# A change to a kernel

A Trainium2 kernel in Tile for eight cores. Each change is traced through the code before it is run; then its result is given, and at the end why.

## The inputs

From the reference program:

~~~python
D_MODEL = 1024
BATCH = 1
SEQ = 128
DEPTH = 2
DEC_BATCH = 1
DEC_SEQ = 512
PAST_LEN = 128
GRID_W = 64
HEAD_DIM = 64
N_HEADS = 8
N_KV_HEADS = 2
ATTN_WIDTH = N_HEADS * HEAD_DIM
KV_WIDTH = N_KV_HEADS * HEAD_DIM
POOL_WIDTH = D_MODEL - ATTN_WIDTH
POOL_WINDOWS = (2, 4, 8, 16)
N_POOL_GROUPS = 4
POOL_GROUP_DIM = POOL_WIDTH // N_POOL_GROUPS
IN_WIDTH = ATTN_WIDTH + 2 * KV_WIDTH + POOL_WIDTH
D_FF = 2816
CONV_WIDTH = 3
Q_BLOCK = 128
ROPE_THETA = 10000.0
EPS = 1e-6
N_MOD = 6
kernel_name = 'hybrid_attn_pool_diffusion_trunk'
_drawn_inputs = setup_float32
def setup_float32(seed: int = 0) -> dict:
    key = jax.random.key(0)
    ks = jax.random.split(key, 24)
    nrm = jax.random.normal
    f32 = jnp.float32
    d = D_MODEL
    return {
        'x_prompt': nrm(ks[0], (BATCH, SEQ, d), f32),
        'x_sample': nrm(ks[1], (DEC_BATCH, DEC_SEQ, d), f32),
        'cache_k': nrm(ks[2], (DEC_BATCH, DEPTH, PAST_LEN, N_KV_HEADS, HEAD_DIM), f32),
        'cache_v': nrm(ks[3], (DEC_BATCH, DEPTH, PAST_LEN, N_KV_HEADS, HEAD_DIM), f32),
        'c': nrm(ks[4], (DEC_BATCH, d), f32),
        'c_ctx': nrm(ks[5], (d,), f32),
        'w_mod': nrm(ks[6], (DEPTH, d, N_MOD * d), f32) * (0.5 * d ** -0.5),
        'b_mod': nrm(ks[7], (DEPTH, N_MOD * d), f32) * 0.01,
        'norm1_g': 1.0 + 0.05 * nrm(ks[8], (DEPTH, d), f32),
        'w_in': nrm(ks[9], (DEPTH, d, IN_WIDTH), f32) * d ** -0.5,
        'q_norm_g': 1.0 + 0.05 * nrm(ks[10], (DEPTH, HEAD_DIM), f32),
        'k_norm_g': 1.0 + 0.05 * nrm(ks[11], (DEPTH, HEAD_DIM), f32),
        'w_pool': nrm(ks[12], (DEPTH, N_POOL_GROUPS, POOL_GROUP_DIM, POOL_GROUP_DIM), f32) * POOL_GROUP_DIM ** -0.5,
        'pool_scale': 1.0 + 0.05 * nrm(ks[13], (DEPTH, POOL_WIDTH), f32),
        'w_out': nrm(ks[14], (DEPTH, d, d), f32) * d ** -0.5,
        'norm2_g': 1.0 + 0.05 * nrm(ks[15], (DEPTH, d), f32),
        'w_up': nrm(ks[16], (DEPTH, d, 2 * D_FF), f32) * d ** -0.5,
        'conv_w': nrm(ks[17], (DEPTH, CONV_WIDTH, 2 * D_FF), f32) * CONV_WIDTH ** -0.5,
        'conv_b': nrm(ks[18], (DEPTH, 2 * D_FF), f32) * 0.01,
        'w_down': nrm(ks[19], (DEPTH, D_FF, d), f32) * D_FF ** -0.5,
        'final_norm_g': 1.0 + 0.05 * nrm(ks[20], (d,), f32),
    }
def setup_float32(seed=0):
    import zlib
    import numpy as np
    out = dict(_drawn_inputs(seed))
    spreads = {}
    factors = {'cache_k': 8.0,
     'cache_v': 6.665,
     'b_mod': 3.696,
     'q_norm_g': 8.0,
     'pool_scale': 3.926,
     'conv_b': 8.0}
    for name, (base, spread) in spreads.items():
        noise = np.random.default_rng([zlib.crc32(name.encode()), seed]).standard_normal(out[name].shape)
        drawn = base * np.exp(spread * noise) if base else spread * noise
        out[name] = __import__('jax').numpy.asarray(drawn.astype(out[name].dtype))
    for name, factor in factors.items():
        out[name] = (out[name] * factor).astype(out[name].dtype)
    return out
def setup_inputs():
    return {k: jnp.asarray(v).astype(jnp.bfloat16) for k, v in setup_float32(0).items()}
~~~

## The kernel

This version passes the check below. Parts that the changes do not touch are left out, as marked.

~~~python
import numpy as np
from concourse import mybir
import concourse.bass as bass
BF = mybir.dt.bfloat16
F32 = mybir.dt.float32
HF = mybir.dt.float16
AF = mybir.ActivationFunctionType
OP = mybir.AluOpType
AX = mybir.AxisListType
PSUM = bass.MemoryType.PSUM
F32R = mybir.dt.float32r
EPS = 1e-6
NT = 640
CH = [(0, 256, 0), (256, 256, 0), (512, 128, 1)]
GROUPS = [list(range(8))]
MW = [128, 128, 96]
def input_shard_spec():
    eight = ("core_a", "core_b", "hbm")
    return {
        "x_sample": (None, None, eight),
        "x_prompt": (None, None, eight),
        "c": (None, eight),
        "c_ctx": (eight,),
        "w_mod": (None, eight, None),
        "norm1_g": (None, eight),
        "norm2_g": (None, eight),
        "final_norm_g": (eight,),
        "w_out": (None, None, eight),
        "w_down": (None, eight, None),
        "cache_k": (None, None, None, "core_a", None),
        "cache_v": (None, None, None, "core_a", None),
    }
def _tables():
# ... lines 34 to 52 left out
    cos, sin = np.cos(ang), np.sin(ang)
    pb = np.zeros((4, 128, 6, 128), np.float32)
    def band(w, L):
        m = np.zeros((L, L), np.float32)
        for q in range(L):
            lo, hi = max(q - w // 2, 0), min(q + (w - w // 2), L)
            m[lo:hi, q] = 1.0 / (hi - lo)
            m[q, q] -= 1.0
        return m
    for gi, w in enumerate((2, 4, 8, 16)):
        m = band(w, 512)
        pb[gi, :, 0] = m[0:128, 0:128]
        pb[gi, :, 1] = m[128:256, 128:256]
        pb[gi, :, 2] = m[384:512, 384:512]
        pb[gi, :, 3] = m[0:128, 128:256]
        pb[gi, :, 4] = m[256:384, 128:256]
        pb[gi, :, 5] = band(w, 128)
    small = np.concatenate([ident, blk, perm], axis=1)
    trig = np.concatenate([cos, sin], axis=1)
    return small.astype(bf), trig.astype(np.float16), pb.reshape(512, 768).astype(np.float16)
class _InOrder:
    def __init__(self, tc, engine):
        self._tc, self._engine = tc, engine
    def __getattr__(self, name):
        call = getattr(self._engine, name)
        def run(*args, **kw):
            return self._tc.keep_in_program_order(call(*args, **kw))
        return run
def kernel(tc, ins, outs):
    nc = tc.nc
    V, S, T = (_InOrder(tc, e) for e in (nc.vector, nc.scalar, nc.tensor))
    G, SP = _InOrder(tc, nc.gpsimd), nc.sync
# ... lines 85 to 93 left out
    with es:
        cp = es.enter_context(tc.tile_pool(name="const", bufs=1))
        wp = es.enter_context(tc.tile_pool(name="work", bufs=2))
        pm = es.enter_context(tc.tile_pool(name="pm", bufs=4, space=PSUM))
        ps2 = es.enter_context(tc.tile_pool(name="ps2", bufs=1, space=PSUM))
        wide = [ps2.tile([128, 1024], F32, name=f"wide{i}") for i in range(2)]
        turn = [0]
        def ct(shape, dt, name, tag=None):
            return cp.tile(shape, dt, name=name, tag=tag or name)
        def table(name):
            S.preload_act_table_set(name)
        def tab(inst):
            return inst
        def scoped(label):
            def deco(fn):
                def run(*a):
                    tag = "_".join(str(v) for v in a if isinstance(v, int))
                    with nc.named_scope(f"{label}_{tag}"):
                        return fn(*a)
                return run
            return deco
        chain = {"after": None, "prev": [], "depth": 2}
        sync = mybir.DependencyInfo(mybir.DependencyClass.Sync, mybir.DependencyReason.DATA)
        def load(out, in_):
            d = SP.dma_start(out=out, in_=in_)
            if chain["after"] is not None:
                tc.add_manual_dep(d.ins, chain["after"].ins.name, sync, reason="later load")
                depth = chain["depth"]
                if len(chain["prev"]) >= depth:
                    tc.add_manual_dep(d.ins, chain["prev"][-depth].ins.name, sync, reason="few loads in flight")
                chain["prev"].append(d)
# ... lines 125 to 132 left out
        SP.dma_start(out=xown[:, 4, :], in_=ins["x_prompt"][0])
        wmod = [ct([128, 6144], BF, "wmod0", "wmod"), None]
        def load_wmod(l, j0, j1):
            load(out=wmod[l][:, j0 * 1024:j1 * 1024], in_=ins["w_mod"][l][:, j0 * 1024:j1 * 1024])
# ... lines 137 to 145 left out
        win = [ct([128, 8, 512], BF, "win0")]
# ... lines 147 to 160 left out
        def load_qk(l):
            w = ins["w_in"][l].rearrange("(k p) f -> p k f", p=128)
            load(out=win[l][:, :, 0:64], in_=w[:, :, bass.ds(pid * 64, 64)])
            load(out=win[l][:, :, 64:128], in_=w[:, :, bass.ds(kvh * 64 + 512, 64)])
        def load_vu(l):
            w = ins["w_in"][l].rearrange("(k p) f -> p k f", p=128)
            load(out=win[l][:, :, 128:192], in_=w[:, :, bass.ds(kvh * 64 + 640, 64)])
            load(out=win[l][:, :, 192:256], in_=w[:, :, bass.ds(pid * 64 + 768, 64)])
        def load_kv_all(l):
            w = ins["w_in"][l].rearrange("(k p) f -> p k f", p=128)
            load(out=win[l][:, :, 256:512], in_=w[:, :, 512:768])
        def load_out(l):
            w = ins["w_out"][l]
            load(out=wo1[l][64:128, :, :], in_=w[0:512, :].rearrange("(r c) n -> c r n", c=64))
            load(out=wo2[l][:], in_=w[512:1024, :].rearrange("(g d) n -> d g n", d=128))
            load(out=wpl[l][:], in_=ins["w_pool"][l].rearrange("g c d -> c g d"))
        def load_up(l):
            w = ins["w_up"][l].rearrange("(k p) f -> p k f", p=128)
            for h in range(2):
                for k in (0, 4):
                    load(out=wup[l][:, k:k + 4, h * 352:h * 352 + 352], in_=w[:, k:k + 4, bass.ds(pid * 352 + h * 2816, 352)])
        def load_down(l):
            load(out=wdn[l][:, 0:2, :], in_=ins["w_down"][l, 0:256, :].rearrange("(k p) f -> p k f", p=128))
            load(out=wdn[l][0:96, 2, :], in_=ins["w_down"][l, 256:352, :])
# ... lines 185 to 190 left out
        def load_rest(l):
            load_kv_all(l)
# ... lines 193 to 201 left out
        X = ct([128, NT], F32, "X")
# ... lines 203 to 207 left out
        Z = [ct([128, 514], HF, f"Z{m}") for m in range(6)]
        Zp = [ct([128, 130], HF, f"Zp{m}") for m in range(6)]
        def init_rest():
            G.memset(ones_r[:], 1.0)
            for l in range(2):
                G.memset(bup[l][:], 0.0)
            G.memset(cw[:], 0.0)
            G.memset(nmp[:], 0.0)
            for m in range(6):
                G.memset(Z[m][:, 0:514:513], 0.0)
                G.memset(Zp[m][:, 0:130:129], 0.0)
        def init_att(E, l):
            E.memset(kT[l][64:65, :], 1.0)
            E.memset(kTp[l][64:65, :], 1.0)
            E.memset(vu[l][:, :, 0:64], 1.0)
            E.memset(vuc_t[:, l, 0:64], 1.0)
        def per_chunk(fn):
            return [fn(ci, c) for ci, c in enumerate(CH)]
        mod_r = [ct([128, 8, 4], F32, "modr0"), ct([128, 8, 8], F32, "modr1"), ct([128, 8, 12], F32, "modr2")]
        mix_r = [per_chunk(lambda ci, c: ct([128, 8, c[1]], HF, f"mixr_{ci}"))] * 2
        ag2_r = [per_chunk(lambda ci, c: ct([128, 8, c[1]], HF, f"ag2r_{ci}"))] * 2
        ag2_q = [per_chunk(lambda ci, c: ct([8, c[1]], F32R, f"ag2q_{ci}"))] * 2
        dn_r = [per_chunk(lambda ci, c: ct([128, 8, c[1]], HF, f"dnr_{ci}"))] * 2
        ag1_q = per_chunk(lambda ci, c: ct([8, c[1]], F32R, f"ag1q_{ci}"))
        fin_b = per_chunk(lambda ci, c: ct([128, 4 * (c[1] // 128) * 130], F32, f"finr_{ci}"))
        ag1_r = [fin_b[ci][:, 0:4 * W].bitcast(HF).rearrange("p (r w) -> p r w", r=8) for ci, (t0, W, s) in enumerate(CH)]
        fin_r = [fin_b[ci][:].rearrange("p (r w) -> p r w", r=8) for ci, (t0, W, s) in enumerate(CH)]
        sh8 = [ct([128, 8, 2], F32, "sh80"), ct([128, 8, 2], F32, "sh81"), ct([128, 8, 8], F32, "sh82")]
        shared = [t[:] for t in mod_r + sh8]
        for grp in (mix_r[0], ag2_r[0], ag2_q[0], dn_r[0], ag1_q, fin_b):
            shared += [t[:] for t in grp]
        cc = es.enter_context(tc.collective(replica_groups=GROUPS, shared_outs=shared, sems=45))
        sems = iter(cc.sems)
        def ag(dst, src):
            sem = next(sems)
            inc = cc.remote_dma_broadcast_einops(dst[:], src, remote_sem=sem, repeat="R p f -> S p R f")
            cc.wait_inc(sem, inc, acquire=[dst[:]])
        def ag_row(dst, src):
            sem = next(sems)
            inc = cc.remote_dma_broadcast_einops(dst[:], src, remote_sem=sem, repeat="R p f -> S (R p) f")
            cc.wait_inc(sem, inc, acquire=[dst[:]])
        def a2a(dst, src):
            sem = next(sems)
            inc = cc.remote_dma_broadcast_einops(dst[:], src, remote_sem=sem, rearrange="R p S f -> S p R f")
            cc.wait_inc(sem, inc, acquire=[dst[:]])
        def mm(out, lhsT, rhs, k, n):
            return T.matmul(out, lhsT, rhs, start=(k == 0), stop=(k == n - 1))
        def bank(name="acc"):
            return pm.tile([128, 512], F32, name=name, tag="acc")
        csil = ct([2, 128], HF, "csil")
        table("silu_and_others")
        tab(S.activation(csil[:], crow[:], AF.Silu))
        table("natural_log_exp_and_others")
        p = bank()
        mm(p[:, 0:2], csil[:], ident[0:2, 0:2], 0, 1)
# ... lines 263 to 267 left out
        def mod_send(l, j0, j1, i):
            n = j1 - j0
            pj = bank()
            for r in range(8):
                for j in range(n):
                    c = (r * n + j) * 2
                    o = (j0 + j) * 1024 + r * 128
                    mm(pj[:, c:c + 2], wmod[l][:, o:o + 128], sT[:], 0, 1)
            ms = wp.tile([128, 8, 12], F32, name="ms", tag="ms")
            last = V.tensor_copy(ms[:, :, 0:2 * n], pj[:, 0:16 * n].rearrange("p (r f) -> p r f", r=8))
            a2a(mod_r[i], ms[:, :, 0:2 * n])
            return last
        @scoped('mod_recv')
        def mod_recv(l, j0, j1, i):
            n = j1 - j0
            red = wp.tile([128, 12], F32, name="red", tag="red")
            V.tensor_reduce(red[:, 0:2 * n], mod_r[i][:].rearrange("p r f -> p f r"), AX.X, OP.add)
            V.tensor_tensor(
                m[l][:, j0:j1, :],
                red[:, 0:2 * n].rearrange("p (j s) -> p j s", s=2),
                ovT[:, 6 * l + j0:6 * l + j1].unsqueeze(2).to_broadcast([128, n, 2]),
                OP.add,
            )
        G1 = [ct([128, 2], F32, f"G1{l}") for l in range(2)]
        G2 = [ct([128, 2], F32, f"G2{l}") for l in range(2)]
        def prep_ov():
            p = bank()
            mm(p[:, 0:19], ov[:], ident[0:19, 0:19], 0, 1)
            V.tensor_copy(ovT[:], p[:, 0:19])
# ... lines 297 to 301 left out
        def prep_att(l):
            V.tensor_scalar(cosg[l][:], trig[:, 0:512], ovT[:, 17 + l:18 + l], None, OP.mult)
            V.tensor_scalar(permg[l][:], perm, ovT[:, 17 + l:18 + l], None, OP.mult)
        @scoped('prep_crk')
        def prep_crk(l):
            p = bank()
            mm(p[0:64, 0:128], crk[l], ident, 0, 1)
            V.tensor_copy(kT[l][0:64, 0:128], p[0:64, 0:128])
        wplT = [None, None]
        wos = [None, None]
        @scoped('prep_pool')
        def prep_pool(l):
            if l == 0:
                p = bank()
                mm(p[:, 0:8], psr[:], ident[0:8, 0:8], 0, 1)
                V.tensor_copy(pscT[:], p[:, 0:8])
            G.tensor_copy(weff[l][64:128, :, :], wo1[l][64:128, :, :])
            wos[l] = wp.tile([128, 4, 128], HF, name="wos", tag="wos", bufs=1)
            for g in range(4):
                G.tensor_scalar(wos[l][:, g, :], wo2[l][:, g, :], pscT[:, 4 * l + g:4 * l + g + 1], None, OP.mult)
        def prep_out(l):
            p = bank()
            for g in range(4):
                mm(p[:, g * 128:(g + 1) * 128], wpl[l][:, g, :], ident, 0, 1)
            wplT[l] = wp.tile([128, 4, 128], HF, name="wplT", tag="wplT", bufs=1)
            S.activation(wplT[l][:].rearrange("p g d -> p (g d)"), p[:], AF.Copy)
            yield
            for hh in range(2):
                p = bank()
                for r in range(4 * hh, 4 * hh + 4):
                    g, half = r // 2, r % 2
                    mm(p[0:64, (r % 4) * 128:(r % 4 + 1) * 128], wplT[l][:, g, half * 64:half * 64 + 64], wos[l][:, g, :], 0, 1)
                dst = weff[l][0:64, 4 * hh:4 * hh + 4, :].rearrange("p r n -> p (r n)")
                if hh == l:
                    S.activation(dst, p[0:64, :], AF.Copy)
                else:
                    V.tensor_copy(dst, p[0:64, :])
            yield
        def mcol(mt):
            return (mt // 3) * 352 + (mt % 3) * 128
        @scoped('prep_cw')
        def prep_cw():
            p = bank()
            for mt in range(6):
                w = MW[mt % 3]
                mm(p[0:w, mt * 8:mt * 8 + 8], cv[:, mcol(mt):mcol(mt) + w], ident[0:8, 0:8], 0, 1)
            pc = p[:, 0:48].rearrange("p (h i e) -> p h i e", h=2, i=3)
            cc = cw[:].rearrange("p (h i) e -> p h i e", h=2)
            V.tensor_copy(cc[:, :, 0:2, :], pc[:, :, 0:2, :])
            V.tensor_copy(cc[0:96, :, 2:3, :], pc[0:96, :, 2:3, :])
        class Stage:
            def __init__(self, label, gen):
                self.label, self.gen = label, gen
            def __call__(self, n=1):
                out = None
                for _ in range(n):
                    with nc.named_scope(self.label):
                        out = next(self.gen)
                return out
            def rest(self):
                with nc.named_scope(self.label):
                    for _ in self.gen:
                        pass
        def stage(label):
            def deco(fn):
                def make(*a):
                    tag = "_".join(str(v) for v in a if isinstance(v, int))
                    return Stage(f"{label}_{tag}", fn(*a))
                return make
            return deco
        bqk = [ct([128, 1], F32, f"bqk{l}") for l in range(2)]
        bvu = [ct([1, 128], HF, f"bvu{l}") for l in range(2)]
# ... lines 374 to 376 left out
        def bias1(l):
            shh = wp.tile([128, 8, 2], HF, name="shh", tag="shh")
            V.tensor_copy(shh[:], sh8[2 * l][:, :, 0:2])
            yield
            p = bank("pb1")
            for k in range(8):
                mm(p[:, 0:1], win[l][:, k, 0:128], shh[:, k, 0:1], k, 8)
            for k in range(8):
                mm(p[0:1, 128:256], shh[:, k, 0:1], win[l][:, k, 128:256], k, 8)
            V.tensor_copy(bqk[l][:], p[:, 0:1])
            V.tensor_copy(bvu[l][:], p[0:1, 128:256])
            yield
        def bias2(l):
            shh = wp.tile([128, 8, 2], HF, name="shh", tag="shh")
            V.tensor_copy(shh[:], sh8[l + 1][:, :, 6 * l:6 * l + 2])
            yield
            p = bank("pb2")
# ... lines 394 to 401 left out
            b = bup[l][:].rearrange("p (m s) -> p m s", s=2)
            V.tensor_tensor(bcv[l][:], b, cw[:, :, 3 * l + 1:3 * l + 2].to_broadcast([128, 6, 2]), OP.mult)
            V.tensor_tensor(bcv[l][:], bcv[l][:], cw[:, :, 6 + l:7 + l].to_broadcast([128, 6, 2]), OP.add)
            yield
        PREP_OUT = stage('prep_out')(prep_out)
        BIAS1 = stage('bias1')(bias1)
        BIAS2 = stage('bias2')(bias2)
        def warm(n):
            for _ in range(n):
                T.matmul(wide[1][:, 768:1024], ident, xown[:, 0:2, :].rearrange("p j f -> p (j f)"), start=True, stop=True)
        @stage('P')
        def P(l, ci, h):
            t0, W, s = CH[ci]
            def vu_tile(j):
                jt = t0 // 128 + j
                p = bank("pvu")
                n = 8 if s else 9
                for k in range(8):
                    mm(p[:, 0:128], h[:, k, j * 128:(j + 1) * 128], win[l][:, k, 128:256], k, n)
                if s == 0:
                    mm(p[:, 0:128], ones_r[:], bvu[l][:], 8, n)
                if s:
                    V.tensor_copy(vu[l][:, jt, 64:192], p[:, 0:128])
                else:
                    S.activation(vu[l][:, jt, 64:192], p[:, 0:128], AF.Copy)
# ... lines 427 to 429 left out
            y = wp.tile([128, W], HF, name="y", tag=f"y{W}")
# ... lines 431 to 434 left out
            sq = wp.tile([128, W], BF, name="sq", tag=f"sq{W}")
            V.tensor_tensor(sq[:], y[:], y[:], OP.mult)
            yield
            vu_tile(0)
# ... lines 439 to 441 left out
            ln = wp.tile([128, W], F32, name="ln", tag=f"ln{W}")
            rs = wp.tile([128, W], HF, name="rs", tag=f"rs{W}")
            S.activation(ln[:], pms[:, 0:W], AF.Ln, bias=eps_t[:])
            S.activation(rs[:], ln[:], AF.Exp, bias=lnb[:], scale=-0.5)
            t1 = wp.tile([128, W], HF, name="t1", tag=f"t1{W}")
            if s == 0:
                prot = bank("prot")
                mm(prot[:, 0:W], permg[l][:], y[:], 0, 1)
                t2 = wp.tile([128, W], HF, name="t2", tag=f"t2{W}")
                V.tensor_tensor(t1[:], y[:], cosg[l][:, t0:t0 + W], OP.mult)
                V.tensor_tensor(t2[:], prot[:, 0:W], trig[:, 512 + t0:512 + t0 + W], OP.mult)
                V.tensor_tensor(t1[:], t1[:], t2[:], OP.add)
                kd = kT[l][0:64, 128 + t0:128 + t0 + W]
            else:
                V.tensor_scalar(t1[:], y[:], ovT[:, 17 + l:18 + l], None, OP.mult)
                kd = kTp[l][0:64, 0:W]
            V.tensor_tensor(kd, t1[64:128, :], rs[64:128, :], OP.mult)
            V.tensor_tensor(qT[l][0:64, t0:t0 + W], t1[0:64, :], rs[0:64, :], OP.mult)
            yield
            if s == 0:
                vu_tile(1)
                yield
            else:
# ... lines 465 to 467 left out
                kv = wp.tile([128, 256], F32, name="kv", tag="kv", bufs=1)
                S.activation(kv[:], p[:, 0:256], AF.Copy)
                yield
                kvo = wp.tile([128, 256], BF, name="kvo", tag="kvo", bufs=1)
                ksq = wp.tile([128, 128], F32, name="ksq", tag="ksq", bufs=1)
                kss = wp.tile([128, 2], F32, name="kss", tag="kss")
# ... lines 474 to 478 left out
                for hh in range(2):
                    V.scalar_tensor_tensor(kvo[:, hh * 64:hh * 64 + 64], kv[:, hh * 64:hh * 64 + 64], kss[:, hh:hh + 1], kgb[l], OP.mult, OP.mult)
                SP.dma_start(out=outs[2][0, l].rearrange("t h d -> t (h d)"), in_=kvo[:, 0:128])
                SP.dma_start(out=outs[3][0, l].rearrange("t h d -> t (h d)"), in_=kvo[:, 128:256])
                yield
        @stage('ATT')
        def ATT(l, ci):
# ... lines 486 to 496 left out
                if nk > 512:
                    T.matmul(sc[:, 512:640], q, keys[0:64, 512:640], start=True, stop=True)
                V.tensor_reduce(nmp[:, jt, 64:65], sc[:, 0:nk], AX.X, OP.max, negate=True)
                yield
            pn = bank("pn")
            for j in range(nq):
                jt = t0 // 128 + j
                T.matmul(pn[0:65, j * 128:(j + 1) * 128], nmp[:, jt, :], ident, start=True, stop=True)
            if ci == 1:
                V.tensor_copy(qT[l][64:65, t0:t0 + W], pn[64:65, 0:W])
            else:
                S.activation(qT[l][64:65, t0:t0 + W], pn[64:65, 0:W], AF.Copy)
            yield
            PT = wp.tile([128, nkt, W], HF, name="PT", tag=f"PT{s}", bufs=2 - s)
            qa = qT[l][0:65, t0:t0 + W]
            for j0 in range(0, nkt, 2):
                n = min(2, nkt - j0)
                p = bank("pst")
                for j in range(j0, j0 + n):
                    T.matmul(p[:, (j - j0) * W:(j - j0 + 1) * W], keys[0:65, j * 128:(j + 1) * 128], qa, start=True, stop=True)
                S.activation(PT[:, j0:j0 + n, :], p[:, 0:n * W].rearrange("p (j w) -> p j w", w=W), AF.Exp)
                yield
            po = bank("po")
            for j in range(nkt):
                if s == 0:
                    vv = vuc[l][:, 0:128] if j == 0 else vu[l][:, j - 1, 0:128]
                else:
                    vv = vu[l][:, 4, 0:128]
                mm(po[:, 0:W], vv, PT[:, j, :], j, nkt)
            ln = wp.tile([128, W], F32, name="aln", tag=f"ln{W}")
            rec = wp.tile([128, W], F32, name="rec", tag=f"rec{W}")
            S.activation(ln[64:128, :], po[0:64, 0:W], AF.Ln)
            S.activation(rec[64:128, :], ln[64:128, :], AF.Exp, scale=-1.0)
            last = V.tensor_tensor(msgs[ci][64:128, :], po[64:128, 0:W], rec[64:128, :], OP.mult)
            ag(mix_r[l][ci], msgs[ci][:])
            yield last
        msgs = [ct([128, W], HF, f"msg{ci}") for ci, (t0, W, s) in enumerate(CH)]
        @stage('POOL')
        def POOL(l, ci):
            t0, W, s = CH[ci]
            pp = bank("pp")
            for j in range(W // 128):
                jt = t0 // 128 + j
                if s:
                    srcs = [(4, 5)]
                else:
                    srcs = [(jt, 0 if jt == 0 else 2 if jt == 3 else 1)]
                    if jt > 0:
                        srcs.append((jt - 1, 3))
                    if jt < 3:
                        srcs.append((jt + 1, 4))
                for i, (sj, b) in enumerate(srcs):
                    mm(pp[0:64, j * 128:(j + 1) * 128], vu[l][:, sj, 128:192], ptab[:, b, :], i, len(srcs))
            if s:
                V.tensor_copy(msgs[ci][0:64, :], pp[0:64, 0:W])
            else:
                S.activation(msgs[ci][0:64, :], pp[0:64, 0:W], AF.Copy)
            yield
        @stage('SQ')
        def SQ(ci, dstq):
            t0, W, s = CH[ci]
            xq = wp.tile([128, W], BF, name="xq", tag=f"xq{W}")
            if s:
                V.tensor_tensor(xq[:], X[:, t0:t0 + W], X[:, t0:t0 + W], OP.mult)
            else:
                S.activation(xq[:], X[:, t0:t0 + W], AF.Square)
            yield
            pq = bank("pq")
            mm(pq[0:1, 0:W], ones_c[:], xq[:], 0, 1)
            qr = wp.tile([1, W], F32R, name="qr", tag=f"qr{W}")
            last = V.tensor_copy(qr[:], pq[0:1, 0:W]) if s else S.activation(qr[:], pq[0:1, 0:W], AF.Copy)
            ag_row(dstq, qr[:])
            yield last
        @stage('XS')
        def XS(ci, Gs, dst):
            t0, W, s = CH[ci]
            hs = wp.tile([128, W], HF, name="hs", tag=f"hs{W}")
            last = V.tensor_scalar(hs[:], X[:, t0:t0 + W], Gs[:, s:s + 1], None, OP.mult)
            ag(dst, hs[:])
            yield last
        @stage('H')
        def H(ci, sh, h, dstq):
            t0, W, s = CH[ci]
            pr = bank("pr")
            mm(pr[:, 0:W], ones8[:], dstq[:], 0, 1)
            ln = wp.tile([128, W], F32, name="rln", tag=f"ln{W}")
            rb = wp.tile([128, W], HF, name="rb", tag=f"rb{W}")
            S.activation(ln[:], pr[:, 0:W], AF.Ln, bias=eps_t[:], scale=1.0 / 1024)
            S.activation(rb[:], ln[:], AF.Exp, scale=-0.5)
            yield
            for a in (0, 2, 4, 6):
                V.tensor_tensor(h[:, a:a + 2, :], h[:, a:a + 2, :], rb[:].unsqueeze(1).to_broadcast([128, 2, W]), OP.mult)
            if sh is not None:
                for k in range(8):
                    V.tensor_scalar(h[:, k, :], h[:, k, :], sh[:, k, 1:2], None, OP.add)
            yield
        @stage('O')
        def O(l, ci):
            t0, W, s = CH[ci]
            p = bank("po2")
            for k in range(8):
                mm(p[:, 0:W], weff[l][:, k, :], mix_r[l][ci][:, k, :], k, 8)
            V.scalar_tensor_tensor(X[:, t0:t0 + W], p[:, 0:W], m[l][:, 2, s:s + 1], X[:, t0:t0 + W], OP.mult, OP.add)
            yield
        A1, A2, B = 0, 1, 2
        C0 = [ct([128, 640], HF, f"C0_{mt}") for mt in range(6)]
        act = [ct([128, NT], HF, f"act{i}") for i in range(3)]
        first_u = []
        @stage('U')
        def U(l, ci):
            t0, W, s = CH[ci]
            h = ag2_r[l][ci]
            o = 512 if s else 0
            a, b = (0, W) if s else (0, 255) if t0 == 0 else (255, 512)
            n = b - a
            def finish(i):
                w = MW[i]
                sl = wp.tile([128, 264], HF, name="sl", tag="sl")
                S.activation(sl[0:w, 0:n], C0[i][0:w, o + a:o + b], AF.Silu)
                E = V if i == 2 or s else G
                E.tensor_tensor(act[i][0:w, o + a:o + b], sl[0:w, 0:n], C0[3 + i][0:w, o + a:o + b], OP.mult)
            for i in range(3):
                w = MW[i]
                for half in range(2):
                    mt = half * 3 + i
                    p = bank("pu")
                    for k in range(8):
                        first_u.append(mm(p[0:w, 0:W], wup[l][:, k, mcol(mt):mcol(mt) + w], h[:, k, :], k, 8))
                    z = Z[mt] if s == 0 else Zp[mt]
                    zt = t0 if s == 0 else 0
                    S.activation(z[0:w, 1 + zt:1 + zt + W], p[0:w, 0:W], AF.Identity, bias=bup[l][0:w, 2 * mt + s:2 * mt + s + 1])
                    cc0 = C0[mt][0:w, t0:t0 + W]
                    bias, scale = cw[0:w, mt, 6 + l:7 + l], cw[0:w, mt, 3 * l + 1:3 * l + 2]
                    if half and i == 2:
                        V.tensor_scalar(cc0, z[0:w, 1 + zt:1 + zt + W], scale, bias, OP.mult, OP.add)
                    else:
                        S.activation(cc0, p[0:w, 0:W], AF.Identity, bias=bcv[l][0:w, mt, s:s + 1], scale=scale)
                    for tap, mm_ in (((0, mt - 3), (0, mt), (2, mt - 3), (2, mt)) if half else ()):
                        zz = Z[mm_] if s == 0 else Zp[mm_]
                        cx = C0[mm_][0:w, o + a:o + b]
                        V.scalar_tensor_tensor(cx, zz[0:w, a + tap:b + tap], cw[0:w, mm_, 3 * l + tap:3 * l + tap + 1], cx, OP.mult, OP.add)
                    if half == 0 and i and ci == A2:
                        finish(i - 1)
                    yield
            for i in range(2 if ci == A2 else 0, 3):
                finish(i)
            yield
        @stage('D')
        def D(l, ci):
            t0, W, s = CH[ci]
            src = mix_r[l][ci]
            for mp in range(4):
                p = bank("pd")
                for mi in range(2):
                    mo = mp * 2 + mi
                    for k in range(3):
                        w = MW[k]
                        mm(p[:, mi * W:(mi + 1) * W], wdn[l][0:w, k, mo * 128:(mo + 1) * 128], act[k][0:w, t0:t0 + W], k, 3)
                o = src[:, 2 * mp:2 * mp + 2, 0:W]
                i = p[:, 0:2 * W].rearrange("p (m w) -> p m w", w=W)
                if mp % 2:
                    S.activation(o, i, AF.Copy)
                else:
                    V.tensor_copy(o, i)
                if mp == 3:
                    a2a(dn_r[l][ci], src[:, :, 0:W])
                yield
        @stage('R')
        def R(l, ci):
            t0, W, s = CH[ci]
            p = bank("prd")
            for k in range(8):
                mm(p[:, 0:W], ident, dn_r[l][ci][:, k, :], k, 8)
            V.scalar_tensor_tensor(X[:, t0:t0 + W], p[:, 0:W], m[l][:, 5, s:s + 1], X[:, t0:t0 + W], OP.mult, OP.add)
            yield
        @stage('FIN')
        def FIN(ci):
            t0, W, s = CH[ci]
            n = W // 128
            xg = wp.tile([128, W], HF, name="xg", tag=f"hs{W}")
            V.tensor_scalar(xg[:], X[:, t0:t0 + W], ovT[:, 16:17], None, OP.mult)
            xq = wp.tile([128, W], BF, name="xq", tag=f"xq{W}")
            S.activation(xq[:], X[:, t0:t0 + W], AF.Square)
            fm = wp.tile([128, 130], F32, name="fm", tag="fm", bufs=3)
            p = bank("pf")
            pq = bank("pfq")
            for j in range(n):
                mm(p[:, j * 128:(j + 1) * 128], xg[:, j * 128:(j + 1) * 128], ident, 0, 1)
            for j in range(n):
                mm(pq[:, j:j + 1], xq[:, j * 128:(j + 1) * 128], ones_c[:], 0, 1)
            S.activation(fm[:, 0:W // 2].bitcast(HF), p[:, 0:W], AF.Copy)
            V.tensor_copy(fm[:, W // 2:W // 2 + n], pq[:, 0:n])
            ag(fin_r[ci], fm[:, 0:W // 2 + n])
            yield
            fr = fin_r[ci]
            ss = wp.tile([128, 2], F32, name="ss", tag="ss")
            V.tensor_reduce(ss[:, 0:n], fr[:, :, W // 2:W // 2 + n].rearrange("p r n -> p n r"), AX.X, OP.add)
            rr = wp.tile([128, 2], F32, name="rr", tag="rr")
            S.activation(rr[:, 0:n], ss[:, 0:n], AF.Ln, bias=eps_t[:], scale=1.0 / 1024)
            S.activation(rr[:, 0:n], rr[:, 0:n], AF.Exp, scale=-0.5)
            for j in range(n):
                ot = wp.tile([128, 8, 128], BF, name="ot", tag="ot", bufs=5)
                src = fr[:, :, j * 64:(j + 1) * 64].bitcast(HF)
                V.tensor_scalar(ot[:, 0:5, :], src[:, 0:5, :], rr[:, j:j + 1], None, OP.mult)
                S.activation(ot[:, 5:8, :], src[:, 5:8, :], AF.Copy, scale=rr[:, j:j + 1])
                dst = outs[0][0] if s else outs[1][0, t0 + j * 128:t0 + (j + 1) * 128, :]
                SP.dma_start(out=dst, in_=ot[:].rearrange("p r f -> p (r f)"))
            yield
        @stage('ENTRY')
        def ENTRY(ci):
            t0, W, s = CH[ci]
            p = bank("px")
            for j in range(W // 128):
                mm(p[:, j * 128:(j + 1) * 128], xown[:, t0 // 128 + j, :], ident, 0, 1)
            V.tensor_copy(X[:, t0:t0 + W], p[:, 0:W])
            yield
        def h1(l, ci):
            return H(ci, sh8[2 * l] if ci == B else None, ag1_r[ci], ag1_q[ci])
        def h2(l, ci):
            return H(ci, None, ag2_r[l][ci], ag2_q[l][ci])
        def x1(l, ci):
            return XS(ci, G1[l], ag1_r[ci])()
        def x2(l, ci):
            return XS(ci, G2[l], ag2_r[l][ci])()
        def go(*stages):
            out = None
            for st in stages:
                out = st(2) if st.label[0] in "HS" else st()
            return out
        go(ENTRY(A1), ENTRY(A2), ENTRY(B))
        go(SQ(A1, ag1_q[A1]))
        chain["after"], chain["depth"] = mod_send(0, 0, 2, 0), 8
        load_vu(0)
        go(SQ(A2, ag1_q[A2]))
        go(SQ(B, ag1_q[B]))
        prep_ov()
        ha1, ha2, hb = h1(0, A1), h1(0, A2), h1(0, B)
        ha1(1)
        mod_recv(0, 0, 2, 0)
        ag(sh8[0], m[0][:, 0, :])
        V.tensor_scalar(G1[0][:], m[0][:, 1, :], 1.0, ovT[:, 12:13], OP.add, OP.mult)
        x1(0, A1)
        x1(0, A2)
        last_h = x1(0, B)
        chain["after"], chain["depth"] = last_h, 3
        load(out=trig[:], in_=d_trig[:, :])
        G.dma_start(out=crk_t[:], in_=ins["cache_k"][0, :, :, 0, :].rearrange("l t d -> t l d"))
        G.dma_start(out=vuc_t[:, :, 64:128], in_=ins["cache_v"][0, :, :, 0, :].rearrange("l t d -> t l d"))
        ha2(1)
        hb(1)
        init_att(V, 0)
        b1 = BIAS1(0)
        b1(1)
        ha1(1)
        ha2(1)
        warm(7)
        b1(1)
        warm(1)
        prep_att(0)
        load(out=ptab[:], in_=d_pool[bass.ds(pgrp * 128, 128), :].rearrange("p (b t) -> p b t", t=128))
        load_out(0)
        for j in range(2, 6):
            load_wmod(0, j, j + 1)
        load_up(0)
        load_kv_all(0)
        G.dma_start(out=kgb_t[:].rearrange("p l d -> p (l d)"), in_=ins["k_norm_g"].rearrange("l d -> (l d)").partition_broadcast(128))
        G.dma_start(out=psr[:], in_=ins["pool_scale"].rearrange("l (g d) -> (l g) d", d=128))
        init_rest()
        init_att(G, 1)
        pa1 = P(0, A1, ag1_r[A1])
        pa1(4)
        for l in range(2):
            aa1, aa2, ab = ATT(l, A1), ATT(l, A2), ATT(l, B)
            if l == 0:
                pa2, pb = P(l, A2, ag1_r[A2]), P(l, B, ag1_r[B])
                pa2(2)
            prep_crk(l)
            pa2(2)
            go(POOL(l, A1))
            if l == 0:
                prep_pool(0)
            else:
                hb(1)
            po = PREP_OUT(l)
            aa1(2)
            aa2(1)
            warm(2)
            aa1(1)
            aa2(1)
            go(POOL(l, A2))
            aa1(2)
            if l == 0:
                mod_send(0, 2, 6, 1)
            aa2(1)
            po(1)
            hb(1)
            aa1(1)
            aa2(1)
            aa1(1)
            if l == 0:
                mod_recv(0, 2, 6, 1)
                ag(sh8[1], m[0][:, 3, :])
                V.tensor_scalar(G2[0][:], m[0][:, 4, :], 1.0, ovT[:, 14:15], OP.add, OP.mult)
            last = aa2(3)
            po(1)
            if l == 0:
                prep_cw()
                b2 = BIAS2(0)
                b2(1)
                chain["after"], chain["depth"] = last, 4
                win.append(ct([128, 8, 512], BF, "win1"))
                wup.append(ct([128, 8, 704], BF, "wup1"))
                wdn.append(ct([128, 3, 1024], BF, "wdn1"))
                load_down(0)
                load_qk(1)
            pb(2)
            if l == 0:
                b2(1)
            ha1, ha2, hb = h2(l, A1), h2(l, A2), h2(l, B)
            sa1, sa2, sb = SQ(A1, ag2_q[l][A1]), SQ(A2, ag2_q[l][A2]), SQ(B, ag2_q[l][B])
            u1, u2, ub = U(l, A1), U(l, A2), U(l, B)
            go(O(l, A1))
            pb(1)
            sa1(2)
            x2(l, A1)
            ab(1)
            if l == 0:
                b2(1)
            go(O(l, A2))
            ab(1)
            sa2(1)
            ha1(1)
            sa2(1)
            x2(l, A2)
            ab(1)
            warm(5)
            ha2(1)
            ha1(1)
            u1(1)
            ha2(1)
            go(POOL(l, B))
            ab(1)
            u1(3)
            go(O(l, B))
            sb(1)
            u1(1)
            sb(1)
            last_h = x2(l, B)
            if l == 0:
                chain["after"], chain["depth"] = last_h, 4
                wmod[1] = ct([128, 6144], BF, "wmod1", "wmod")
                for j in range(6):
                    load_wmod(1, j, j + 1)
                wo1.append(ct([128, 8, 128], BF, "wo11", "wo1"))
                wo2.append(ct([128, 4, 128], BF, "wo21", "wo2"))
                wpl.append(ct([128, 4, 128], BF, "wpl1", "wpl"))
                load_vu(1)
                load_out(1)
                load_up(1)
                load_down(1)
                load_kv_all(1)
            u1(1)
            u2(1)
            hb(1)
            table("silu_and_others")
            u1(1)
            u2(1)
            hb(1)
            u2(4)
            if l == 0:
                mod_send(1, 0, 6, 2)
                prep_pool(1)
            d1, d2, db = D(l, A1), D(l, A2), D(l, B)
            ub(1)
            u2(1)
            ub(3)
            if l == 0:
                mod_recv(1, 0, 6, 2)
                V.tensor_scalar(G1[1][:], m[1][:, 1, :], 1.0, ovT[:, 13:14], OP.add, OP.mult)
                V.tensor_scalar(G2[1][:], m[1][:, 4, :], 1.0, ovT[:, 15:16], OP.add, OP.mult)
                ag(sh8[2], m[1][:, 0:4, :].rearrange("p j s -> p (j s)"))
                prep_att(1)
                b1, b2 = BIAS1(1), BIAS2(1)
            d1(1)
            ub(1)
            d1(1)
            ub(1)
            d1(2)
            ub(1)
            if l == 1:
                pb(1)
                d2(2)
                table("natural_log_exp_and_others")
                pb(1)
                d2(2)
            else:
                d2(4)
            if l == 0:
                sa1, sa2, sb = SQ(A1, ag1_q[A1]), SQ(A2, ag1_q[A2]), SQ(B, ag1_q[B])
                ha1, ha2, hb = h1(1, A1), h1(1, A2), h1(1, B)
                b1(1)
                b2(1)
                b1(1)
                b2(1)
                pb(1)
                go(R(l, A1))
                sa1(2)
                table("natural_log_exp_and_others")
                x1(1, A1)
                b2(1)
                db(4)
                go(R(l, A2))
                ha1(1)
                sa2(2)
                x1(1, A2)
                warm(6)
                ha1(1)
                pa1, pa2, pb1 = P(1, A1, ag1_r[A1]), P(1, A2, ag1_r[A2]), P(1, B, ag1_r[B])
                pa1(1)
                ha2(1)
                pa1(2)
                ha2(1)
                pa1(1)
                pb(1)
                go(R(l, B))
                pa2(1)
                sb(1)
                pa2(1)
                sb(1)
                x1(1, B)
                pb = pb1
            else:
                f = [FIN(ci) for ci in (A1, A2, B)]
                go(R(l, A1))
                db(4)
                go(f[A1], R(l, A2), f[A2])
                go(f[A1], R(l, B), f[B], f[A2], f[B])
~~~

## The check

Each version is built for the chip and then run in the instruction-level simulator with its race detector on. The run must end, and the outputs must be finite and agree with the reference within bounds. A version can fail by a data race, a semaphore race, a deadlock, NaN or inf, wrong values, a read of memory that it has not written, or a refusal by the build. The simulator fills memory that was never written with NaN and refuses most reads of bytes that still belong to an earlier tile. Tile gives a tile its slot at its first write; tiles of one tag take their slots in the order in which the code first writes them, while other ready work may be reordered; a deadlock over slots is found when the kernel is built.

## Change 1, to the kernel above

~~~diff
--- before.py
+++ after.py
@@ -575,21 +575,26 @@
             ag(dst, hs[:])
             yield last
         @stage('H')
-        def H(ci, sh, h, dstq):
+        def H(ci, dst, dstq, Gs=None, sh=None):
             t0, W, s = CH[ci]
             pr = bank("pr")
             mm(pr[:, 0:W], ones8[:], dstq[:], 0, 1)
             ln = wp.tile([128, W], F32, name="rln", tag=f"ln{W}")
-            rb = wp.tile([128, W], HF, name="rb", tag=f"rb{W}")
+            rb = wp.tile([128, W], HF if Gs is None else F32, name="rb", tag=f"rb{W}{Gs is None}", bufs=1)
             S.activation(ln[:], pr[:, 0:W], AF.Ln, bias=eps_t[:], scale=1.0 / 1024)
             S.activation(rb[:], ln[:], AF.Exp, scale=-0.5)
             yield
-            for a in (0, 2, 4, 6):
-                V.tensor_tensor(h[:, a:a + 2, :], h[:, a:a + 2, :], rb[:].unsqueeze(1).to_broadcast([128, 2, W]), OP.mult)
-            if sh is not None:
-                for k in range(8):
-                    V.tensor_scalar(h[:, k, :], h[:, k, :], sh[:, k, 1:2], None, OP.add)
-            yield
+            if Gs is None:
+                last = None
+                for a in (0, 2, 4, 6):
+                    V.tensor_tensor(dst[:, a:a + 2, :], dst[:, a:a + 2, :], rb[:].unsqueeze(1).to_broadcast([128, 2, W]), OP.mult)
+            else:
+                hs = wp.tile([128, W], HF, name="hs", tag=f"hs{W}")
+                last = V.scalar_tensor_tensor(hs[:], X[:, t0:t0 + W], Gs[:, s:s + 1], rb[:], OP.mult, OP.mult)
+                if sh is not None:
+                    last = V.tensor_scalar(hs[:], hs[:], sh[:, s:s + 1], None, OP.add)
+                ag(dst, hs[:])
+            yield last
         @stage('O')
         def O(l, ci):
             t0, W, s = CH[ci]
@@ -711,9 +716,13 @@
             V.tensor_copy(X[:, t0:t0 + W], p[:, 0:W])
             yield
         def h1(l, ci):
-            return H(ci, sh8[2 * l] if ci == B else None, ag1_r[ci], ag1_q[ci])
+            if ci == A1:
+                return H(ci, ag1_r[ci], ag1_q[ci])
+            return H(ci, ag1_r[ci], ag1_q[ci], G1[l], m[l][:, 0, :] if ci == B else None)
         def h2(l, ci):
-            return H(ci, None, ag2_r[l][ci], ag2_q[l][ci])
+            if ci == A1:
+                return H(ci, ag2_r[l][ci], ag2_q[l][ci])
+            return H(ci, ag2_r[l][ci], ag2_q[l][ci], G2[l])
         def x1(l, ci):
             return XS(ci, G1[l], ag1_r[ci])()
         def x2(l, ci):
@@ -736,19 +745,17 @@
         ag(sh8[0], m[0][:, 0, :])
         V.tensor_scalar(G1[0][:], m[0][:, 1, :], 1.0, ovT[:, 12:13], OP.add, OP.mult)
         x1(0, A1)
-        x1(0, A2)
-        last_h = x1(0, B)
+        b1 = BIAS1(0)
+        b1(1)
+        ha2(2)
+        hb(1)
+        last_h = hb(1)
         chain["after"], chain["depth"] = last_h, 3
         load(out=trig[:], in_=d_trig[:, :])
         G.dma_start(out=crk_t[:], in_=ins["cache_k"][0, :, :, 0, :].rearrange("l t d -> t l d"))
         G.dma_start(out=vuc_t[:, :, 64:128], in_=ins["cache_v"][0, :, :, 0, :].rearrange("l t d -> t l d"))
-        ha2(1)
-        hb(1)
         init_att(V, 0)
-        b1 = BIAS1(0)
-        b1(1)
         ha1(1)
-        ha2(1)
         warm(7)
         b1(1)
         warm(1)
@@ -775,8 +782,6 @@
             go(POOL(l, A1))
             if l == 0:
                 prep_pool(0)
-            else:
-                hb(1)
             po = PREP_OUT(l)
             aa1(2)
             aa2(1)
@@ -787,12 +792,11 @@
             aa1(2)
             if l == 0:
                 mod_send(0, 2, 6, 1)
+            aa1(1)
             aa2(1)
             po(1)
-            hb(1)
             aa1(1)
             aa2(1)
-            aa1(1)
             if l == 0:
                 mod_recv(0, 2, 6, 1)
                 ag(sh8[1], m[0][:, 3, :])
@@ -801,17 +805,17 @@
             po(1)
             if l == 0:
                 prep_cw()
-                b2 = BIAS2(0)
-                b2(1)
+            b2 = BIAS2(l)
+            b2(1)
+            if l == 0:
                 chain["after"], chain["depth"] = last, 4
                 win.append(ct([128, 8, 512], BF, "win1"))
                 wup.append(ct([128, 8, 704], BF, "wup1"))
                 wdn.append(ct([128, 3, 1024], BF, "wdn1"))
                 load_down(0)
                 load_qk(1)
+            b2(1)
             pb(2)
-            if l == 0:
-                b2(1)
             ha1, ha2, hb = h2(l, A1), h2(l, A2), h2(l, B)
             sa1, sa2, sb = SQ(A1, ag2_q[l][A1]), SQ(A2, ag2_q[l][A2]), SQ(B, ag2_q[l][B])
             u1, u2, ub = U(l, A1), U(l, A2), U(l, B)
@@ -820,18 +824,16 @@
             sa1(2)
             x2(l, A1)
             ab(1)
-            if l == 0:
-                b2(1)
+            b2(1)
             go(O(l, A2))
             ab(1)
             sa2(1)
             ha1(1)
             sa2(1)
-            x2(l, A2)
+            ha1(1)
             ab(1)
-            warm(5)
+            warm(4)
             ha2(1)
-            ha1(1)
             u1(1)
             ha2(1)
             go(POOL(l, B))
@@ -840,8 +842,7 @@
             go(O(l, B))
             sb(1)
             u1(1)
-            sb(1)
-            last_h = x2(l, B)
+            last_h = sb(1)
             if l == 0:
                 chain["after"], chain["depth"] = last_h, 4
                 wmod[1] = ct([128, 6144], BF, "wmod1", "wmod")
@@ -876,58 +877,48 @@
                 V.tensor_scalar(G2[1][:], m[1][:, 4, :], 1.0, ovT[:, 15:16], OP.add, OP.mult)
                 ag(sh8[2], m[1][:, 0:4, :].rearrange("p j s -> p (j s)"))
                 prep_att(1)
-                b1, b2 = BIAS1(1), BIAS2(1)
+                b1 = BIAS1(1)
+                b1(1)
             d1(1)
             ub(1)
             d1(1)
             ub(1)
             d1(2)
             ub(1)
-            if l == 1:
-                pb(1)
-                d2(2)
-                table("natural_log_exp_and_others")
-                pb(1)
-                d2(2)
-            else:
-                d2(4)
+            d2(4)
             if l == 0:
                 sa1, sa2, sb = SQ(A1, ag1_q[A1]), SQ(A2, ag1_q[A2]), SQ(B, ag1_q[B])
                 ha1, ha2, hb = h1(1, A1), h1(1, A2), h1(1, B)
-                b1(1)
-                b2(1)
-                b1(1)
-                b2(1)
-                pb(1)
                 go(R(l, A1))
                 sa1(2)
                 table("natural_log_exp_and_others")
                 x1(1, A1)
-                b2(1)
                 db(4)
                 go(R(l, A2))
                 ha1(1)
                 sa2(2)
-                x1(1, A2)
-                warm(6)
+                b1(1)
+                pb(1)
                 ha1(1)
+                ha2(1)
                 pa1, pa2, pb1 = P(1, A1, ag1_r[A1]), P(1, A2, ag1_r[A2]), P(1, B, ag1_r[B])
-                pa1(1)
                 ha2(1)
-                pa1(2)
-                ha2(1)
-                pa1(1)
+                pa1(4)
                 pb(1)
                 go(R(l, B))
+                sb(1)
                 pa2(1)
                 sb(1)
                 pa2(1)
-                sb(1)
-                x1(1, B)
+                hb(2)
                 pb = pb1
             else:
                 f = [FIN(ci) for ci in (A1, A2, B)]
                 go(R(l, A1))
+                table("natural_log_exp_and_others")
+                pb(1)
                 db(4)
-                go(f[A1], R(l, A2), f[A2])
+                go(f[A1])
+                go(R(l, A2), f[A2])
+                pb(1)
                 go(f[A1], R(l, B), f[B], f[A2], f[B])
~~~

### Trace

1. Hunks in order.
- `H` takes `(ci, dst, dstq, Gs, sh)`. `rb` moves to tags `rb256True` (HF), `rb256False` and `rb128False` (F32), each `bufs=1`. With `Gs`, `hs` is built from `X`, `Gs` and `rb`, then sent by `ag(dst, hs[:])`.
- `h1`/`h2` keep the old form for A1; A2 and B pass G1 or G2, and B of `h1` also passes `m[l][:, 0, :]`.
- Prologue: `x1` of A2 and B becomes `ha2(2)`, `hb(1)`, `hb(1)`; BIAS1's first step moves up.
- Loop top: two `hb(1)` calls removed, one `aa1(1)` moved.
- BIAS2 now runs in both layers, with its second step before `pb(2)`.
- `x2` of A2 and B removed; `last_h` is now the result of `sb(1)`.
- Tail: BIAS1(1), P(B), H and table calls are reordered.

2. Generator counts, since one `next` too many stops the trace. H yields twice.
- Prologue: ha1 1+1, ha2 2, hb 1+1. `h2`: ha1 1+1, ha2 1+1, hb 1+1. `h1(1, .)`: ha1 1+1, ha2 1+1, hb 2.
- aa1 goes 2, 1, 2, 1, 1 = 7, as before.
- b2 is 1+1+1 in each layer, as before; b1 is 1+1.
- pb in layer 0 is 2+1+1+1 = 5. In layer 1 it is 2+1, one after the table, one after `f[A2]` = 5. The old totals were 5 and 5.
- pa1(4) is one call. pa2 at the tail is 1+1 and then `pa2(2)` at the top of layer 1, total 4. No stage is over-advanced.

3. Semaphores: does `sems=45` still suffice? mod 3, sh8 3, SQ 12, ATT 6, D 6, FIN 3 make 33. XS now serves A1 only: 2 layers × 2 norms = 4. H sends A2 and B: 2 × 2 × 2 = 8. The total is 45. Each send takes its own semaphore, and every core runs the same order.

4. Arithmetic. The old path sent X·G, then multiplied by `rb` and, for B, added `sh[:, k, 1:2]`, the shift of rank k's shard. The new path forms X·G·rb on the own shard and adds `sh[:, s:s+1]` with s = 1, the own shard's shift, before the gather. `pr` is `ones8` against the eight gathered rows, so `rb` covers all 128 partitions with the same norm. A1 and A2 had no shift in H; `bqk` and `bvu` still supply it. The results agree apart from fp16 rounding.

5. Operands: `scalar_tensor_tensor` reads X (F32), one pointer scalar and `rb` (F32), all in SBUF and starting at partition 0, so the different-quadrant hang of the Trainium skill's VectorE page does not arise. The later `tensor_scalar` works in place on `hs` with a pointer scalar. Both are VectorE forms already used in O and FIN.

6. Sources at first read. Prologue: G1[0] is written by `V.tensor_scalar(G1[0][:], ...)` and m[0] by `mod_recv`, both before `ha2(2)`. The slice `m[0][:, 0, :]` is taken earlier, but only read in the second `hb(1)`. X is complete after ENTRY. Layer 0 `h2`: O(A2) precedes sa2 and ha2; O(B) precedes sb and hb. Tail: R(A2), sa2, ha2; R(B), sb, hb. X is not rewritten between the square and the scaled send.

7. Gathered buffers at first read. `ha1(1)`, second part, follows `x1`/`x2` of A1 each time. `u2(1)` comes after the second `ha2(1)`; `ub(1)` after the second `hb(1)`. `pa2(1)` follows ha2, and layer 1's `pb(2)` follows `hb(2)`. Each `ag` waits with `acquire=[dst[:]]` before those reads are traced.

8. Remote overwrite: may a peer write layer 1's `ag1_r[B]` while this core's P(0, B) still reads it? The kv matmuls belong to the fourth pb step (their line is left out), which now runs after `db(4)` and R(A2), so the dn_r exchange no longer covers it. A peer's new send, however, needs `rb`, hence `ag1_q[B]` from all eight cores. This core's row leaves after SQ's `mm(pq[0:1, 0:W], ...)`, which follows pb's fourth step in T's order. The Trainium skill's TensorE page says matmuls complete in program order. The row therefore certifies that the read is over.

9. Same question for `fin_r[B]`, which shares bytes with `ag1_r[B]`. In layer 1 the fourth pb step precedes `db(4)` on T. A peer's FIN(B) follows R(B), which needs dn_r[B] from this core, sent after D's matmuls. That closes it. For A2, the layer 1 send also waits for all rows in `ag1_q[A2]`, long after P(0, A2). `ag2_r[A2]` in layer 1 follows the U(0, A2) reads by the intervening layer exchange.

10. `ag1_q` and `ag2_q` rows: the H reads are now no later than before in the prologue. The layer 1 B row is sent after R(0, B), which needs every core's D(0, B), and that follows its H(0, B). No overlap.

11. Pool tags. Can `bufs=1` on `rb` lock? Each `rb` has its last reader in the second step of the same H, and no second H of the same tag begins between: ha1, ha2 and hb use three tags. `hs256` has two slots, released by completed sends; the next writer waits only on an earlier send. `shh` has two slots and the order BIAS1(0), BIAS2(0), BIAS1(1), BIAS2(1), each ending before the second next begins. Space: `rb` was 2·512 + 2·256 = 1536 bytes and is now 512 + 1024 + 512 = 2048, a growth of 512 bytes.

12. Tables. H's Ln and Exp of B in `h2` run in the first `hb(1)`, before `table("silu_and_others")`; its second step uses V only. At layer 0's tail, ha1, ha2 and hb follow the natural-log table, and so does pb's fifth step. In layer 1 the table precedes both remaining pb steps and FIN, and the last Silu from `ub` is earlier.

13. BIAS2(1) in layer 1: `sh8[2]` columns 6:8 were gathered in layer 0's tail, `wup[1]` is loaded by `load_up(1)`, and the third step comes before `u1(1)`. The body of bias2 is partly left out, but its call count and its inputs are as before. BIAS1(1) finishes before `pa1(4)`, so `bqk[1]` and `bvu[1]` exist.

14. Waiting cycles: `load(out=trig...)` now waits on the B send's last V instruction, which needs rows from peers and nothing from trig or later loads. The loop's `last_h` is SQ(B)'s copy, which depends on loads already issued. Every core sends its row before it waits for rows, so no cross-core cycle appears.

15. Weighing: no fault was found. The riskiest access is the remote write of `ag1_r[B]` in layer 1 against the delayed kv read. It is closed by `mm(pr[:, 0:W], ones8[:], dstq[:], 0, 1)`, which makes every send wait for rows issued after that read. The forecast is that the version passes; what remains open is the left-out lines.

Verdict before the run: it passes the check (chance of passing: 86 in 100).

### Result

The version passed the check.

## Why change 1 passed

A near version failed with a data race:

~~~text
concourse.bass_interp.WorkerRaceCondition: Worker process crashed during simulation: 1 (exit code 1), 2 (exit code 1), 3 (exit code 1), 4 (exit code 1), 5 (exit code 1), 6 (exit code 1), 7 (exit code 1), 8 (exit code 1)
Worker 1 raised bass_rust.RaceCondition: Multi-core race on finr_2_200: prior op issued by core 0, current op issued by core 5 (detected on core 0)
WRITE(finr_2_200) without proper synchronization with prior op READ(finr_2_200) which is core 0 PE instruction #2143, but this WRITE is only synchronized with core 0 PE instructions through #2132.
[cut]
~~~

From that version to this one:

~~~diff
--- before.py
+++ after.py
@@ -917,7 +917,7 @@
                 go(R(l, A1))
                 table("natural_log_exp_and_others")
+                pb(1)
                 db(4)
                 go(f[A1])
-                pb(1)
                 go(R(l, A2), f[A2])
                 pb(1)
~~~

The tightest place is chunk B's gather buffer in layer 1. `ag1_r` and `fin_r` are both views of `fin_b`, so a peer's `ag(fin_r[ci], ...)` in `FIN(B)` overwrites the `h` that `P(1, B)` reads. The push does not ask the receiver whether it is done: `cc.wait_inc` with `acquire=` holds only this core's later accesses. A peer's write must therefore depend on something core 0 sends after its last read.

In this version `pb(1)`, likely the step with the kv matmuls (their lines are left out), stands before `db(4)`. On the in-order `T`, D's matmuls follow those reads, and `a2a(dn_r[l][ci], ...)` leaves after them. A peer's `R(l, B)` needs that message, and `f[B]` reads the X it produces. FIN(A1)'s exchange, sent later still, also follows the reads.

The near version moved only this `pb(1)` to after `go(f[A1])`. Core 5's WRITE of `finr_2_200` was then synchronized with core 0's PE only through #2132, while the READ was #2143. The message does not name the matmul; it is likely one of kv's. The rule comes from the aliasing in the code, the settled meaning of `wait_inc` and the message.

The trace in hindsight. The forecast was right. Step 9 decided it: it saw that `fin_r[B]` shares bytes with `ag1_r[B]` and that the fourth pb step precedes `db(4)`. The recounts hold: 45 semaphores, pb totals of 5 in each layer, `rb` from 1536 to 2048 bytes. Step 15 ranked the layer 1 write of `ag1_r[B]` as riskiest; the near run broke at the `fin_r[B]` overwrite of step 9 instead. Steps 8 and 9 placed the kv matmuls in the fourth pb step from left-out lines, and step 13 rested partly on bias2's unseen body. The pass settles these doubts for the simulator; a chip run is not run.

To carry over. When a stage that reads a remotely written, aliased buffer is moved later, check for each peer write into those bytes that it depends on a message this core sends after the last read.
